# A change to a kernel

A Trainium2 kernel in Tile. Each change is traced through the code before it is run; then its result is given, and at the end why.

## The inputs

From the reference program:

~~~python
D_MODEL = 1024
BATCH = 1
SEQ = 512
DEPTH = 2
N_MIXERS = 2
N_A = (DEPTH + 1) // 2
N_B = DEPTH // 2
D_RNN = 1280
LRU_BLOCKS = 16
LRU_BLOCK_W = D_RNN // LRU_BLOCKS
LRU_C = 8.0
LRU_CONV_W = 4
ATTN_GROUPS = ((128, 1), (512, 4), (2048, 16))
N_GROUPS = len(ATTN_GROUPS)
N_HEADS = 16
HEAD_DIM = D_MODEL // N_HEADS
D_ATTN = N_HEADS * HEAD_DIM
D_FF = 2816
FF_CONV_W = 3
LN_EPS = 1e-5
DN_ALPHA = (2 * DEPTH) ** 0.25
DN_BETA = (8 * DEPTH) ** -0.25
NEG = -1e30
kernel_name = "hybrid_rglru_dilated_attn_encoder"
_drawn_inputs = setup_inputs
def setup_inputs(seed: int = 0) -> dict:
    key = jax.random.key(seed)
    ks = jax.random.split(key, 20)
    f32 = jnp.float32
    nrm = lambda k, shape, scale: jax.random.normal(k, shape, f32) * scale
    u = jax.random.uniform(ks[9], (N_A, 2, D_RNN), f32, 0.9, 0.999)
    a0 = u ** (1.0 / LRU_C)
    return {
        "x": jax.random.normal(ks[0], (BATCH, SEQ, D_MODEL), f32),
        "ln_g": 1.0 + nrm(ks[1], (DEPTH, 2, D_MODEL), 0.02),
        "ln_b": nrm(ks[2], (DEPTH, 2, D_MODEL), 0.02),
        "rg_w_in": nrm(ks[3], (N_A, D_MODEL, 2 * D_RNN), D_MODEL ** -0.5),
        "rg_conv_w": nrm(ks[4], (N_A, LRU_CONV_W, D_RNN), LRU_CONV_W ** -0.5),
        "rg_conv_b": nrm(ks[5], (N_A, D_RNN), 0.01),
        "rg_w_a": nrm(ks[6], (N_A, 2, LRU_BLOCKS, LRU_BLOCK_W, LRU_BLOCK_W), LRU_BLOCK_W ** -0.5),
        "rg_b_a": nrm(ks[7], (N_A, 2, D_RNN), 0.01),
        "rg_w_x": nrm(ks[8], (N_A, 2, LRU_BLOCKS, LRU_BLOCK_W, LRU_BLOCK_W), LRU_BLOCK_W ** -0.5),
        "rg_b_x": nrm(ks[10], (N_A, 2, D_RNN), 0.01),
        "rg_lam": jnp.log(a0) - jnp.log1p(-a0),
        "rg_w_out": nrm(ks[11], (N_A, D_RNN, D_MODEL), DN_BETA * D_RNN ** -0.5),
        "at_w_qkv": nrm(ks[12], (N_B, D_MODEL, N_GROUPS * 3 * D_ATTN), D_MODEL ** -0.5),
        "at_w_o": nrm(ks[13], (N_B, D_ATTN, D_MODEL), DN_BETA * D_ATTN ** -0.5),
        "ff_w_up": nrm(ks[14], (DEPTH, D_MODEL, 2 * D_FF), D_MODEL ** -0.5),
        "ff_conv_w": nrm(ks[15], (DEPTH, FF_CONV_W, D_FF), FF_CONV_W ** -0.5),
        "ff_conv_b": nrm(ks[16], (DEPTH, D_FF), 0.01),
        "ff_w_down": nrm(ks[17], (DEPTH, D_FF, D_MODEL), DN_BETA * D_FF ** -0.5),
    }
def setup_inputs(seed=0):
    import zlib
    import numpy as np
    out = dict(_drawn_inputs(seed))
    spreads = {}
    factors = {'rg_conv_b': 2.672, 'rg_b_a': 64.0, 'rg_b_x': 64.0, 'ff_conv_b': 8.0}
    for name, (base, spread) in spreads.items():
        noise = np.random.default_rng([zlib.crc32(name.encode()), seed]).standard_normal(out[name].shape)
        drawn = base * np.exp(spread * noise) if base else spread * noise
        out[name] = __import__('jax').numpy.asarray(drawn.astype(out[name].dtype))
    for name, factor in factors.items():
        out[name] = (out[name] * factor).astype(out[name].dtype)
    return out
~~~

## The kernel

This version passes the check below. Parts that the changes do not touch are left out, as marked.

~~~python
import math
from collections import deque
from contextlib import ExitStack
import concourse.bass as bass
import concourse.tile as tile
from concourse import mybir
from concourse._compat import with_exitstack
F32 = mybir.dt.float32
F32R = mybir.dt.float32r
I32 = mybir.dt.int32
AF = mybir.ActivationFunctionType
# ... lines 12 to 19 stand in the diff
    def __init__(self, pool, n, prefix):
        self.pool, self.prefix = pool, prefix
        self.free = deque(range(n))
# ... lines 23 to 39 stand in the diff
    KD = D // 128
    NT = S // 128
    DR = rg_w_out.shape[1]
    NR = DR // 128
    DFF = ff_w_down.shape[1]
    NF = DFF // 128
# ... lines 46 to 49 left out
    const = ctx.enter_context(tc.tile_pool(name="const", bufs=1))
    sb = Arena(ctx.enter_context(tc.tile_pool(name="slots", bufs=1)), NSLOT, "s")
    small = ctx.enter_context(tc.tile_pool(name="small", bufs=2))
    ps = Arena(ctx.enter_context(tc.tile_pool(name="ps", bufs=1, space=bass.MemoryType.PSUM)), 8, "b")
    ctx.enter_context(tc.manual_schedule())
    def bank(name):
        return ps.get([128, 512], F32, name)
    def pair(name):
        return sb.get([128, 2, 512], F32R, name)
    def f(ap):
        return ap.bitcast(F32)
# ... lines 61 to 63 left out
    io = const.tile([128, 128], I32, name="io")
    nc.gpsimd.iota(io, pattern=[[1, 128]], base=0, channel_multiplier=-1)
    nc.vector.tensor_scalar(ident, io, 0.0, None, op0=OP.is_equal)
# ... lines 67 to 74 stand in the diff
    def load_rows(name, parts):
        n = sum(p.shape[0] for p in parts)
        raw = const.tile([n, 128], F32, name=name + "r")
# ... lines 78 to 82 left out
    def turn_rows(name, raw, n):
        b = bank("pt")
        nc.tensor.transpose(b[:, :n], raw, ident[:n, :n])
        tab = const.tile([128, n], F32, name=name)
        nc.vector.tensor_copy(tab, b[:, :n])
        ps.put(b)
        return tab
    def rows(ap):
        return ap.rearrange("a (f p) -> (a f) p", p=128)
    loaders = []
    raws, parts, dead = {}, {}, set()
    at = {"load": 0, "split": 0}
    def load_to(i):
        while at["load"] <= min(i, len(loaders) - 1):
            j = at["load"]
            raws[j] = sb.get([128, 1024], F32, "wraw")
            loaders[j](raws[j])
            at["load"] += 1
    def split_to(i):
        while at["split"] <= min(i, len(loaders) - 1):
            j = at["split"]
            load_to(j)
# ... lines 105 to 111 stand in the diff
            at["split"] += 1
    ahead = [AHEAD_DMA, AHEAD_SPLIT]
    def weights(i):
        split_to(i + ahead[1])
        load_to(i + ahead[0])
        return parts[i]
    def done(i):
        for t in parts.pop(i):
            sb.put(t)
    def add_cols(w, c0):
        wv = w.rearrange("(k p) c -> p k c", p=128)
        loaders.append(lambda raw: nc.sync.dma_start(
            raw.rearrange("p (k c) -> p k c", c=128), wv[:, :, c0:c0 + 128]))
    def add_rows(w, k):
        loaders.append(lambda raw: nc.sync.dma_start(raw, w[128 * k:128 * k + 128, :]))
    def add_half(w, c0, hf):
        wv = w.rearrange("(k p) c -> p k c", p=128)
        loaders.append(lambda raw: nc.sync.dma_start(
            raw.rearrange("p (k c) -> p k c", c=256), wv[:, 4 * hf:4 * hf + 4, c0:c0 + 256]))
    def add_gates(t):
        f0 = 128 * t
        moves = []
        for blk in range(f0 // BW, (f0 + 127) // BW + 1):
# ... lines 135 to 139 left out
        def go(raw):
            nc.gpsimd.memset(raw, 0.0)
            v = raw.rearrange("p (d a q c) -> p d a q c", d=2, a=2, q=2)
            for blk, q, r0, r1, tin, c0, c1 in moves:
                for a, w in ((0, rg_w_a), (1, rg_w_x)):
                    nc.sync.dma_start(
                        v[r0 - 128 * tin:r1 - 128 * tin, :, a, q, c0 - f0:c1 - f0],
                        w[0, :, blk, r0 - BW * blk:r1 - BW * blk, c0 - BW * blk:c1 - BW * blk]
                        .rearrange("d r c -> r d c"))
        loaders.append(go)
    def passes(o, lhs, rhs, start, stop, skip=False):
# ... lines 151 to 162 stand in the diff
    def load_ln(l, j):
        g = sb.get([128, D], F32, "lng")
        b = sb.get([128, D], F32, "lnb")
        for t, src in ((g, ln_g), (b, ln_b)):
# ... lines 167 to 170 left out
        st = small.tile([128, 2, 6], F32, name="st")
# ... lines 172 to 182 left out
        nc.vector.scalar_tensor_tensor(xt[t], xt[t], rs, b, op0=OP.mult, op1=OP.add)
    def turn(t):
        for q in range(KD // 4):
            b = bank("tx")
            for k in range(4):
                nc.tensor.transpose(b[:, 128 * k:128 * k + 128], xt[t][:, 128 * (4 * q + k):128 * (4 * q + k) + 128], ident)
            o = (slice(None), slice(4 * q, 4 * q + 4), slice(128 * t, 128 * t + 128))
            bv = b.rearrange("p (k c) -> p k c", c=128)
# ... lines 191 to 196 stand in the diff
        def mm(t, h, k):
            if k == 0:
                bk[t, h] = bank(f"o{t}{h}")
# ... lines 200 to 202 left out
        for k in range(nk - tail):
# ... lines 204 to 207 left out
            done(i0 + k)
            free_lhs(k)
# ... lines 210 to 226 stand in the diff
        bs = [bank(nm) for nm in names]
        for u in range(n):
            cols_unit(bs[u], i0 + u, 0, 256)
        turn(2)
        turn(3)
        for u in range(n):
            cols_unit(bs[u], i0 + u, 256, 512)
        return bs
# ... lines 235 to 241 stand in the diff
            t1 = small.tile([128, 512], F32, name="t1", bufs=2)
            nc.scalar.activation(t1, bg, AF.Identity, bias=tab[:, 3 * NF + fi:3 * NF + fi + 1],
                                 scale=tab[:, NF + fi:NF + fi + 1])
# ... lines 245 to 257 left out
        bs = first_units(i0, 4, ["g0", "v0", "g1", "v1"])
        for fi in range(NF):
            if fi < 2:
# ... lines 261 to 266 stand in the diff
            bv = bank("v")
            cols_unit(bv, i0 + 2 * fi + 1)
            gate(fi, bv)
        load_ln(l, 1)
        token_phase(i0 + 2 * NF, lambda k: (hh[k][:, 0], hh[k][:, 1]), NF, lambda k: sb.put(hh.pop(k)), last)
    def add_ffn(l):
        for fi in range(NF):
            add_cols(ff_w_up[l], DFF + 128 * fi)
# ... lines 275 to 292 stand in the diff
        e = const.tile([128, n2], F32, name="sp_e")
        q = const.tile([128, n2], F32, name="sp_q")
# ... lines 295 to 301 stand in the diff
        nc.vector.tensor_scalar(e, e, 0.0, None, op0=OP.max)
        nc.vector.tensor_scalar(s2, q, 2.0, None, op0=OP.add)
        nc.vector.reciprocal(s2, s2)
# ... lines 305 to 307 left out
        for m in (17, 15, 13, 11, 9, 7, 5, 3, 1):
            nc.vector.tensor_tensor(p8, p8, s2, OP.mult)
            nc.vector.tensor_scalar(p8, p8, 1.0 / m, None, op0=OP.add)
        nc.vector.tensor_tensor(p8, p8, q, OP.mult)
# ... lines 312 to 319 stand in the diff
            u = u32[t][:, t % 2]
            c = lambda k: tab[:, k * NR + t:k * NR + t + 1]
            nc.scalar.activation(u, b, AF.Identity, bias=tab[:, CB + t:CB + t + 1], scale=c(2))
            for k, sh in ((0, -2), (1, -1), (3, 1)):
                d0, d1 = max(0, -sh), 512 - max(0, sh)
                nc.vector.scalar_tensor_tensor(u[:, d0:d1], b[:, d0 + sh:d1 + sh], c(k), u[:, d0:d1],
                                               op0=OP.mult, op1=OP.add)
# ... lines 327 to 430 stand in the diff
        tmp = sb.get([128, 1024], F32, "dtmp")
        for r in range(4):
            q = slice(32 * r, 32 * r + 32)
            it = lambda o, n, base: nc.gpsimd.iota(o, pattern=[[1, n]], base=base, channel_multiplier=-4,
# ... lines 435 to 454 left out
        mi = const.tile([128, 128], I32, name="mi")
        nc.vector.tensor_scalar(mi, io, 3, None, op0=OP.bitwise_and)
# ... lines 457 to 469 stand in the diff
            if which == "q":
                qa = sb.get([128, 2, 512], F32R, "q")
                if g == 0:
                    src = lambda lo, hi: b[lo:hi].rearrange("p (n i r) -> p n r i", n=4, r=4)
                    dst = lambda h, lo, hi: qa[lo:hi, h].rearrange("p (n r i) -> p n r i", n=4, r=4)
# ... lines 475 to 483 left out
            else:
# ... lines 485 to 492 left out
                for h in range(2):
                    a, z = 64 * h, 64 * h + 64
                    o, oz = 64 - a, 128 - a
                    nc.scalar.activation(dst(ka[:, h], a, z), src(a, z), AF.Copy)
                    nc.scalar.activation(dst(ka[:, h], o, oz), src(a, z), AF.Copy)
# ... lines 498 to 549 stand in the diff
            nc.vector.tensor_scalar(st[:, w, 0, h, :], st[:, w, 0, h, :], 0.125, None, op0=OP.mult)
            for b in range(4):
                nc.scalar.activation(P[:, b, :], P[:, b, :], AF.Exp, bias=st[:, w, 0, h, b:b + 1], scale=0.125,
                                     accum_out=st[:, w, 1, h, b:b + 1])
        def merge(p):
            st = stats[p]
            sx = small.tile([128, 2, 2, 4], F32, name="sx")
            ss = small.tile([128, 2, 2, 4], F32, name="ss")
# ... lines 558 to 593 stand in the diff
            else:
# ... lines 595 to 603 stand in the diff
            hq = 2 * (p % 2) + h
            def v(g, c):
# ... lines 606 to 611 left out
            for n in range(2):
                nc.tensor.matmul(ov0, v(0, s), pt[:, n, 0:256].rearrange("p (b r i) -> p r b i", b=2, r=4),
                                 start=(s == 0 and n == 0), stop=False, skip_group_check=True)
                for g in (1, 2):
                    nc.tensor.matmul(ov[:, s, :], v(g, s), pt[:, n, 128 + 128 * g:256 + 128 * g],
# ... lines 617 to 638 stand in the diff
            for z in range(2):
                V[g, z] = sb.get([128, 2, 512], F32R, f"V{g}")
            for t in range(4):
                b = bank("v")
                for k in range(KD):
                    w = wv[k // 4]
                    if g == 0 and t == 0:
                        lhs = [e[:, k, :] for e in ends]
                    else:
# ... lines 648 to 653 stand in the diff
                if g == 0:
                    dst = V[g, t // 2][:, t % 2]
                else:
                    if t % 2 == 0:
                        st = sb.get([128, 2, 512], F32R, "vst")
                    dst = st[:, t % 2]
                dv = dst.rearrange("p (h z d) -> p h z d", h=4, z=2)
                src = b[:, :256].rearrange("p (h d) -> p h d", h=4)
                nc.scalar.activation(dv[:, :, 0, :], src, AF.Copy)
                nc.vector.tensor_tensor(dv[:, :, 1, :], src, f(dv[:, :, 0, :]), OP.subtract)
# ... lines 664 to 670 stand in the diff
            for xx in (xhi, xlo):
                e = sb.get([128, KD, 128], F32R, "ends")
                nc.gpsimd.tensor_copy(e[:, :, 0:64], f(xx[:, :, 0:64]))
                nc.gpsimd.tensor_copy(e[:, :, 64:128], f(xx[:, :, 448:512]))
# ... lines 675 to 744 stand in the diff
def kernel(**inputs):
# ... lines 746 to 752 left out
    for name in _INS:
        a = _np.ascontiguousarray(inputs[name])
        arrays[f"in_{name}_dram"] = a
        args.append(nc.dram_tensor(f"in_{name}_dram", a.shape, _mybir.dt.from_np(a.dtype), kind="ExternalInput").ap())
    for i, (shape, dtype) in enumerate(_OUTS):
        dt = _mybir.dt.from_np(_np.dtype(dtype))
        args.append(nc.dram_tensor(f"out_{i}_dram", shape, dt, kind="ExternalOutput").ap())
# ... lines 760 to 764 left out
~~~

## The check

Each version is built for the chip and then run in the instruction-level simulator with its race detector on. The run must end, and the outputs must be finite and agree with the reference within bounds. A version can fail by a data race, a semaphore race, a deadlock, NaN or inf, wrong values, a read of memory that it has not written, or a refusal by the build. The simulator fills memory that was never written with NaN and refuses most reads of bytes that still belong to an earlier tile. Tile gives a tile its slot at its first write; tiles of one tag take their slots in the order in which the code first writes them, while other ready work may be reordered; a deadlock over slots is found when the kernel is built. The race detector takes semaphore waits and drains, with what follows from them, as order. Queue order serves between TensorE's matmuls and transposes, except in the row-tile case below; on another engine it does not order a compute instruction's write after an earlier compute instruction's read, whatever the distance. It also counts as data races, when nothing orders them, two engines on one PSUM bank and 32-partition quadrant, reads included; two matmuls from different row tiles of one tiling mode into one bank and quadrant; and two Pool instructions in which different Q7 cores both read or both write the same 16 partitions, the cores being counted from each operand's start partition. A wait on an engine's compute instruction covers its earlier compute instructions. Most reads of SBUF or PSUM bytes last written under another tensor's name are refused, padding included.

## Change 1, to the kernel above

~~~diff
--- before.py
+++ after.py
@@ -12,8 +12,8 @@
 OP = mybir.AluOpType
 AX = mybir.AxisListType
 BIG = 1e33
-NSLOT = 39
-TAIL = 4
+NSLOT = 40
+TAIL = 6
 AHEAD_DMA = 4
 AHEAD_SPLIT = 2
 class Arena:
@@ -23,17 +23,18 @@
         self.of = {}
         self.low = n
     def get(self, shape, dtype, name):
+        assert self.free, (self.prefix, name, sorted(x[2] for x in self.of.values()))
         i = self.free.popleft()
         self.low = min(self.low, len(self.free))
         t = self.pool.tile(shape, dtype, name=name, tag=f"{self.prefix}{i}", bufs=1)
-        self.of[id(t)] = (i, t)
+        self.of[id(t)] = (i, t, name)
         return t
     def put(self, t):
         self.free.append(self.of.pop(id(t))[0])
 @with_exitstack
 def encoder(ctx: ExitStack, tc: tile.TileContext, x, ln_g, ln_b, rg_w_in, rg_conv_w, rg_conv_b,
             rg_w_a, rg_b_a, rg_w_x, rg_b_x, rg_lam, rg_w_out, at_w_qkv, at_w_o, ff_w_up,
-            ff_conv_w, ff_conv_b, ff_w_down, out, dbg=None):
+            ff_conv_w, ff_conv_b, ff_w_down, out):
     nc = tc.nc
     DEPTH = ln_g.shape[0]
     S, D = x.shape[1], x.shape[2]
@@ -67,8 +68,8 @@
     mhalf = const.tile([128, 1], F32, name="mhalf")
     nc.vector.memset(mhalf, -0.5)
     xt = []
-    def load_x():
-        for t in range(NT):
+    def load_x(ts=range(4)):
+        for t in ts:
             a = sb.get([128, D], F32, f"x{t}")
             nc.sync.dma_start(a, x[0, 128 * t:128 * t + 128, :])
             xt.append(a)
@@ -105,7 +106,10 @@
             raw = raws.pop(j)
             hi = sb.get([128, 1024], F32R, "whi")
             lo = sb.get([128, 1024], F32R, "wlo")
-            nc.scalar.activation(hi, raw, AF.Copy)
+            if j % 2 and j < 3 * NR:
+                nc.vector.tensor_copy(hi, raw)
+            else:
+                nc.scalar.activation(hi, raw, AF.Copy)
             nc.vector.tensor_tensor(lo, raw, f(hi), OP.subtract)
             sb.put(raw)
             parts[j] = (hi, lo)
@@ -151,12 +155,26 @@
         for n, (a, b) in enumerate(((0, 0), (0, 1), (1, 0))):
             nc.tensor.matmul(o, lhs[a], rhs[b], start=start and n == 0, stop=stop and n == 2,
                              skip_group_check=skip)
+    queues = []
+    later = deque()
+    clock, free_at = [0], [0]
+    def tick():
+        clock[0] += 1
+        while later and later[0][0] <= clock[0]:
+            later.popleft()[1]()
+        if clock[0] >= free_at[0]:
+            for q in queues:
+                if q and q[0][0](clock[0]):
+                    q.popleft()[1]()
+                    free_at[0] = clock[0] + 2
+                    return
     def cols_unit(b, i, s0=0, s1=S):
         w = weights(i)
         wv = [v.rearrange("p (k c) -> p k c", c=128) for v in w]
         for k in range(KD):
             passes(b[:, s0:s1], [v[:, k, :] for v in wv], [xhi[:, k, s0:s1], xlo[:, k, s0:s1]],
                    k == 0, k == KD - 1)
+            tick()
         if s1 == S:
             done(i)
     lnt = {}
@@ -191,6 +209,14 @@
             nc.scalar.activation(xhi[o], bv, AF.Copy)
             nc.vector.tensor_tensor(xlo[o], bv, f(xhi[o]), OP.subtract)
             ps.put(b)
+    def finish(t, banks, i1, last):
+        if not last:
+            if t >= 2:
+                turn(t - 2)
+            split_to(i1 + t)
+        layer_norm(t, banks)
+        if last:
+            nc.sync.dma_start(out[0, 128 * t:128 * t + 128, :], xt[t])
     def token_phase(i0, lhs, nk, free_lhs, last=False):
         bk = {}
         tail = min(TAIL, nk)
@@ -210,17 +236,14 @@
         for t in range(NT):
             for h in range(2):
                 for k in range(nk - tail, nk):
-                    weights(i0 + k)
+                    if t == 0 and h == 0:
+                        weights(i0 + k)
                     mm(t, h, k)
             if t == NT - 1:
                 for k in range(nk - tail, nk):
                     done(i0 + k)
                     free_lhs(k)
-            layer_norm(t, [bk[t, 0], bk[t, 1]])
-            if last:
-                nc.sync.dma_start(out[0, 128 * t:128 * t + 128, :], xt[t])
-            elif t >= 2:
-                turn(t - 2)
+            finish(t, [bk[t, 0], bk[t, 1]], i0 + nk, last)
         sb.put(lnt["g"])
         sb.put(lnt["b"])
     def first_units(i0, n, names):
@@ -235,7 +258,7 @@
     def split_pair(dst, src, eng_hi=None):
         nc.scalar.activation(dst[:, 0], src, AF.Copy)
         nc.vector.tensor_tensor(dst[:, 1], src, f(dst[:, 0]), OP.subtract)
-    def ffn(l, i0, tab, last):
+    def ffn(l, i0, tab, last, between=None):
         hh = {}
         state = {}
         def conv(fi, bg):
@@ -261,6 +284,8 @@
                 conv(fi, bs[2 * fi])
                 gate(fi, bs[2 * fi + 1])
                 continue
+            if fi == 6 and between:
+                between()
             bg = bank("g")
             cols_unit(bg, i0 + 2 * fi)
             conv(fi, bg)
@@ -275,18 +300,28 @@
             add_cols(ff_w_up[l], 128 * fi)
         for k in range(NF):
             add_rows(ff_w_down[l], k)
-    SUBS = ((0, 1, 2), (3, 4), (5, 6, 7), (8, 9))
+    SUBS = (2, 5, 7, 9)
+    LEAD = 4
+    DL = (8, 10, 3)
+    EARLY = 7
+    GELU = (9,)
+    RGA = [6, 4]
     def add_rglru():
+        for t in range(LEAD):
+            add_cols(rg_w_in[0], DR + 128 * t)
         for t in range(NR):
-            add_cols(rg_w_in[0], DR + 128 * t)
-        for sub in SUBS:
-            for t in sub:
-                add_gates(t)
-            for t in sub:
+            add_gates(t)
+            if t + LEAD < NR:
+                add_cols(rg_w_in[0], DR + 128 * (t + LEAD))
+            if t < EARLY:
                 add_cols(rg_w_in[0], 128 * t)
+        for t in range(EARLY, NR):
+            add_cols(rg_w_in[0], 128 * t)
         for k in range(NR):
             add_rows(rg_w_out[0], k)
-    def rglru(i0, tab):
+    def rglru(i0, raw):
+        b0 = first_units(i0, 2, ["u0", "u1"])
+        tab = turn_rows("rgt", *raw)
         CB, BA, BX, LM = 4 * NR, 5 * NR, 7 * NR, 9 * NR
         n2 = 2 * NR
         lam = tab[:, LM:LM + n2]
@@ -295,7 +330,6 @@
         s2 = const.tile([128, n2], F32, name="sp_s2")
         n8 = const.tile([128, n2], F32, name="sp_n8")
         p8 = const.tile([128, n2], F32, name="sp_p8")
-        n16 = const.tile([128, n2], F32, name="sp_n16")
         nc.vector.tensor_scalar(e, lam, -1.0, None, op0=OP.mult)
         nc.vector.tensor_tensor(q, lam, e, OP.max)
         nc.scalar.activation(q, q, AF.Exp, scale=-1.0)
@@ -312,8 +346,7 @@
         nc.vector.scalar_tensor_tensor(p8, p8, 2.0, e, op0=OP.mult, op1=OP.add)
         nc.vector.tensor_scalar(p8, p8, 8.0, None, op0=OP.mult)
         nc.vector.tensor_scalar(n8, p8, -1.0, None, op0=OP.mult)
-        nc.vector.tensor_scalar(n16, p8, -2.0, None, op0=OP.mult)
-        u32, uhl, xs = {}, {}, {}
+        u32, uhl, sides = {}, {}, {}
         def conv(t, b):
             if t % 2 == 0:
                 u32[t] = u32[t + 1] = sb.get([128, 2, 512], F32, "u32")
@@ -327,104 +360,156 @@
             ps.put(b)
             uhl[t] = pair("u")
             split_pair(uhl[t], u)
+            if t:
+                make_side(t - 1)
         def side(t):
             if t % 5 == 0:
                 return uhl[t + 1], False
             if t % 5 == 4:
                 return uhl[t - 1], False
-            v = pair("side")
-            nc.gpsimd.tensor_copy(v[0:64], f(uhl[t + 1][0:64]))
-            nc.gpsimd.tensor_copy(v[64:128], f(uhl[t - 1][64:128]))
-            return v, True
-        i = i0
-        b0 = first_units(i, 2, ["u0", "u1"])
+            return sides.pop(t), True
+        def make_side(t):
+            if 0 < t % 5 < 4:
+                sides[t] = v = pair("side")
+                nc.vector.tensor_copy(v[0:64], f(uhl[t + 1][0:64]))
+                nc.vector.tensor_copy(v[64:128], f(uhl[t - 1][64:128]))
+        r, ii, th, y = {}, {}, {}, {}
+        it = iter(range(i0, i0 + 3 * NR))
+        ahead[:] = RGA
+        def u_unit(t):
+            b = bank("u")
+            cols_unit(b, next(it))
+            conv(t, b)
+        def g_unit(t):
+            sd, own = side(t)
+            i = next(it)
+            v = [w.rearrange("p (m q c) -> p m q c", m=4, q=2) for w in weights(i)]
+            r[t] = sb.get([128, 2, 512], F32, "r")
+            ii[t] = sb.get([128, 2, 512], F32, "i")
+            th[t] = sb.get([128, 2, 512], F32, "th")
+            for m in range(4):
+                b = bank("gate")
+                for qq, uu in ((0, uhl[t]), (1, sd)):
+                    passes(b, [w[:, m, qq, :] for w in v], [uu[:, 0], uu[:, 1]], qq == 0, qq == 1)
+                    tick()
+                d = m // 2
+                dst, bias = ((r[t], BA), (ii[t], BX))[m % 2]
+                nc.scalar.activation(dst[:, d], b, AF.Sigmoid, bias=tab[:, bias + d * NR + t:bias + d * NR + t + 1])
+                ps.put(b)
+                if m % 2 == 0:
+                    nc.scalar.activation(th[t][:, d], r[t][:, d], AF.Tanh, scale=p8[:, d * NR + t:d * NR + t + 1])
+            done(i)
+            if own:
+                sb.put(sd)
+            u = u32[t][:, t % 2]
+            nc.gpsimd.tensor_tensor(ii[t], ii[t], u[:, None, :].to_broadcast([128, 2, 512]), OP.mult)
+            if t % 2:
+                sb.put(u32[t])
+            if t:
+                sb.put(uhl[t - 1])
+            if t == NR - 1:
+                sb.put(uhl[t])
+        def decay(sub):
+            e2 = {}
+            for t in sub:
+                e2[t] = sb.get([128, 2, 512], F32, "e2")
+                for d in range(2):
+                    c = d * NR + t
+                    nc.scalar.activation(r[t][:, d], r[t][:, d], AF.Exp, scale=n8[:, c:c + 1])
+                nc.gpsimd.tensor_tensor(e2[t], r[t], r[t], OP.mult)
+            for t in sub:
+                nc.vector.scalar_tensor_tensor(th[t], e2[t], 1.0, th[t], op0=OP.add, op1=OP.mult)
+                sb.put(e2[t])
+            def root():
+                for t in sub:
+                    nc.scalar.activation(th[t], th[t], AF.Sqrt)
+            def scan(t):
+                h = th[t]
+                nc.vector.tensor_tensor(h, h, ii[t], OP.mult)
+                sb.put(ii[t])
+                nc.vector.tensor_tensor_scan(h[:, 0], r[t][:, 0], h[:, 0], 0.0, OP.mult, OP.add)
+                nc.vector.tensor_tensor_scan(h[:, 1, ::-1], r[t][:, 1, ::-1], h[:, 1, ::-1], 0.0, OP.mult, OP.add)
+                nc.gpsimd.tensor_tensor(h[:, 0], h[:, 0], h[:, 1], OP.add)
+                sb.put(r[t])
+            now = clock[0]
+            later.append((now + DL[0], root))
+            for n, t in enumerate(sub):
+                later.append((now + DL[1] + DL[2] * n, lambda t=t: scan(t)))
+            if sub[-1] in GELU:
+                lo = done_y[0]
+                ts = range(lo, sub[0])
+                done_y[0] = sub[0]
+                later.append((now + DL[1] + DL[2] * len(sub), lambda: gelu(ts)))
+                for n, t in enumerate(ts):
+                    later.append((now + DL[1] + DL[2] * (len(sub) + n) + 3, lambda t=t: product(t)))
+        ga = {}
+        done_y = [0]
+        def y_unit(t):
+            b = bank("gb")
+            cols_unit(b, next(it))
+            if t % 2 == 0:
+                ga[t] = ga[t + 1] = sb.get([128, 2, 512], F32, "ga")
+            nc.scalar.activation(ga[t][:, t % 2], b, AF.Copy)
+            ps.put(b)
+        def gelu(ts):
+            for t in ts:
+                nc.scalar.activation(ga[t][:, t % 2], ga[t][:, t % 2], AF.Gelu_apprx_tanh)
+        def product(t):
+            g = ga[t][:, t % 2]
+            nc.vector.tensor_tensor(g, g, th[t][:, 0], OP.mult)
+            sb.put(th[t])
+            y[t] = pair("y")
+            split_pair(y[t], g)
+            if t % 2:
+                sb.put(ga[t])
+        next(it), next(it)
+        for t in range(NT):
+            sb.put(xt[t])
         conv(0, b0[0])
         conv(1, b0[1])
-        for t in range(2, NR):
-            b = bank("u")
-            cols_unit(b, i + t)
-            conv(t, b)
-        i += NR
-        for t in range(NT):
-            sb.put(xt[t])
-        y = {}
-        for sub in SUBS:
-            r, ii, th = {}, {}, {}
-            for t in sub:
-                sd, own = side(t)
-                hi, lo = weights(i)
-                v = [w.rearrange("p (m q c) -> p m q c", m=4, q=2) for w in (hi, lo)]
-                r[t] = sb.get([128, 2, 512], F32, "r")
-                ii[t] = sb.get([128, 2, 512], F32, "i")
-                for m in range(4):
-                    b = bank("gate")
-                    for qq, uu in ((0, uhl[t]), (1, sd)):
-                        passes(b, [w[:, m, qq, :] for w in v], [uu[:, 0], uu[:, 1]], qq == 0, qq == 1)
-                    d = m // 2
-                    dst, bias = ((r[t], BA), (ii[t], BX))[m % 2]
-                    nc.scalar.activation(dst[:, d], b, AF.Sigmoid, bias=tab[:, bias + d * NR + t:bias + d * NR + t + 1])
-                    ps.put(b)
-                done(i)
-                i += 1
-                if own:
-                    sb.put(sd)
-                th[t] = sb.get([128, 2, 512], F32, "th")
-                for d in range(2):
-                    nc.scalar.activation(th[t][:, d], r[t][:, d], AF.Tanh, scale=p8[:, d * NR + t:d * NR + t + 1])
-                u = u32[t][:, t % 2]
-                nc.gpsimd.tensor_tensor(ii[t], ii[t], u[:, None, :].to_broadcast([128, 2, 512]), OP.mult)
-                if t % 2:
-                    sb.put(u32[t])
-            for t in range(sub[0], sub[-1] + 1):
-                pass
-            gb = {}
-            for n, t in enumerate(sub):
-                gb[t] = bank("gb")
-                cols_unit(gb[t], i)
-                i += 1
-                if n == 0:
-                    for tt in sub:
-                        e2 = sb.get([128, 2, 512], F32, "e2")
-                        for d in range(2):
-                            c = d * NR + tt
-                            nc.scalar.activation(e2[:, d], r[tt][:, d], AF.Exp, scale=n16[:, c:c + 1])
-                            nc.scalar.activation(r[tt][:, d], r[tt][:, d], AF.Exp, scale=n8[:, c:c + 1])
-                        nc.vector.scalar_tensor_tensor(th[tt], e2, 1.0, th[tt], op0=OP.add, op1=OP.mult)
-                        sb.put(e2)
-            for t in sub:
-                nc.scalar.activation(th[t], th[t], AF.Sqrt)
-                nc.vector.tensor_tensor(th[t], th[t], ii[t], OP.mult)
-                sb.put(ii[t])
-                nc.vector.tensor_tensor_scan(th[t][:, 0], r[t][:, 0], th[t][:, 0], 0.0, OP.mult, OP.add)
-                nc.vector.tensor_tensor_scan(th[t][:, 1, ::-1], r[t][:, 1, ::-1], th[t][:, 1, ::-1], 0.0, OP.mult, OP.add)
-                nc.vector.tensor_tensor(th[t][:, 0], th[t][:, 0], th[t][:, 1], OP.add)
-            for t in sub:
-                g = r[t][:, 0]
-                nc.scalar.activation(g, gb[t], AF.Gelu_apprx_tanh)
-                ps.put(gb[t])
-                nc.vector.tensor_tensor(g, g, th[t][:, 0], OP.mult)
-                y[t] = pair("y")
-                split_pair(y[t], g)
-                sb.put(th[t])
-                sb.put(r[t])
-            if sub[-1] % 5 == 4:
-                for t in range(sub[-1] - 4, sub[-1] + 1):
-                    sb.put(uhl[t])
+        for t in range(2, LEAD):
+            u_unit(t)
+        pend = []
+        for t in range(NR):
+            g_unit(t)
+            pend.append(t)
+            if t in SUBS:
+                decay(pend)
+                pend = []
+            if t + LEAD < NR:
+                u_unit(t + LEAD)
+            if t < EARLY:
+                y_unit(t)
+        for t in range(EARLY, NR):
+            y_unit(t)
+        while later:
+            tick()
+        gelu(range(done_y[0], NR))
+        for t in range(done_y[0], NR):
+            product(t)
+        i = next(it, i0 + 3 * NR)
         xt.clear()
         load_x()
         load_ln(0, 0)
         token_phase(i, lambda k: (y[k][:, 0], y[k][:, 1]), NR, lambda k: sb.put(y.pop(k)))
+    ORDER = [u for c in range(4) for u in (("qk", 2 * c), ("qk", 2 * c + 1), ("v", c))]
+    def add_wo(w, k, h):
+        loaders.append(lambda raw: nc.sync.dma_start(
+            raw.rearrange("p (k c) -> p k c", c=512),
+            w[128 * k:128 * k + 256, 512 * h:512 * h + 512].rearrange("(k p) c -> p k c", p=128)))
     def add_attention():
-        for c in range(4):
-            for p in (2 * c, 2 * c + 1):
-                for g in range(3):
-                    add_cols(at_w_qkv[0], 3 * D * g + 128 * p)
-                    add_cols(at_w_qkv[0], 3 * D * g + D + 128 * p)
+        for kind, n in ORDER:
             for g in range(3):
-                for hf in range(2):
-                    add_half(at_w_qkv[0], 3 * D * g + 2 * D + 256 * c, hf)
-        for k in range(KD):
-            add_rows(at_w_o[0], k)
+                if kind == "qk":
+                    add_cols(at_w_qkv[0], 3 * D * g + 128 * n)
+                    add_cols(at_w_qkv[0], 3 * D * g + D + 128 * n)
+                else:
+                    for hf in range(2):
+                        add_half(at_w_qkv[0], 3 * D * g + 2 * D + 256 * n, hf)
+        for h in range(2):
+            for k in range(0, KD, 2):
+                add_wo(at_w_o[0], k, h)
+    dist = []
     def distances():
         d0 = const.tile([128, 3, 256], F32, name="d0")
         d12 = const.tile([128, 2, 128], F32, name="d12")
@@ -457,13 +542,12 @@
         nc.vector.tensor_scalar(tmp[:, :128], mi, 0.0, BIG, op0=OP.is_gt, op1=OP.mult)
         nc.vector.tensor_tensor(d12[:, 1, :], d12[:, 1, :], tmp[:, :128], OP.add)
         sb.put(tmp)
-        return d0, d12
+        dist.extend((d0, d12))
     def attention(i0, d0, d12):
         slopes = [2.0 ** (-8.0 * (h + 1) / H) for h in range(H)]
         qk, P0, P12, V = {}, {}, {}, {}
         o32, ohl = {}, {}
         stats = {}
-        todo = deque()
         def cls(b, lo=0, hi=128):
             return b[lo:hi].rearrange("p (j r) -> p r j", r=4)
         def evac(p, g, which, b):
@@ -498,52 +582,71 @@
                     nc.vector.tensor_tensor(dst(kl, a, z), src(a, z), f(dst(ka[:, h], a, z)), OP.subtract)
                 qk[p, g, "k"] = (ka, kl)
             ps.put(b)
-        def score(p, g):
-            qa = qk.pop((p, g, "q"))
-            ka, kl = qk.pop((p, g, "k"))
-            if g == 0:
-                stats[p] = small.tile([128, 2, 2, 2, 4], F32, name="stats", bufs=2)
-                P0[p] = [sb.get([128, 4, 256], F32, "P0") for h in range(2)]
-                P12[p] = [sb.get([128, 4, 2, 128], F32, "P12") for h in range(2)]
+        scores, values = deque(), deque()
+        queues.extend((scores, values))
+        def after(n):
+            t = clock[0] + n
+            return lambda now: now >= t
+        def keys(t, lo, hi, blk):
+            st = {0: (0, 64), 3: (320, 64)}.get(blk, (128 * blk - 64, 128))
+            s = t[lo:hi]
+            return bass.AP(tensor=s.tensor, offset=s.offset + st[0], ap=[list(s.ap[0]), [st[1], 2], [1, 128]])
+        def score0(p, h, half):
+            qa, (ka, kl) = qk[p, 0, "q"], qk[p, 0, "k"]
+            hs = slice(64 * h, 64 * h + 64)
+            sl = -8.0 * slopes[2 * p + h]
+            if half == 0:
+                if h == 0:
+                    stats[p] = small.tile([128, 2, 2, 2, 4], F32, name="stats", bufs=2)
+                P0[p, h] = sb.get([128, 4, 256], F32, "P0")
+            b = bank("s0")
+            for z in range(2):
+                blk = 2 * half + z
+                o = b[:, 256 * z:256 * z + 256].rearrange("p (a c) -> p a c", a=2)
+                js = slice(128 * blk, 128 * blk + 128)
+                nc.tensor.matmul(o, qa[:, h, js], keys(ka[:, h], 0, 128, blk), start=True, stop=False)
+                nc.tensor.matmul(o, qa[hs, h, js], keys(kl, 64 * h, 64 * h + 64, blk), start=False, stop=True)
+            for z in range(2):
+                blk = 2 * half + z
+                nc.vector.scalar_tensor_tensor(
+                    P0[p, h][:, blk, :], d0[:, (0, 1, 1, 2)[blk], :], sl, b[:, 256 * z:256 * z + 256],
+                    op0=OP.mult, op1=OP.add)
+            ps.put(b)
+            if half:
+                softmax(p, h, 0, P0[p, h])
+                if h:
+                    drop(p, 0)
+        def score12(p, h, g):
+            qa, (ka, kl) = qk[p, g, "q"], qk[p, g, "k"]
+            hs = slice(64 * h, 64 * h + 64)
+            if g == 1:
+                P12[p, h] = sb.get([128, 4, 2, 128], F32, "P12")
+            b = bank("s12")
+            for r in range(4):
+                c = slice(128 * r, 128 * r + 128)
+                nc.tensor.matmul(b[:, c], qa[:, h, c], ka[:, h, c], start=True, stop=False)
+                nc.tensor.matmul(b[:, c], qa[hs, h, c], kl[hs, c], start=False, stop=True)
+            nc.vector.scalar_tensor_tensor(
+                P12[p, h][:, :, g - 1, :], d12[:, g - 1:g, :].to_broadcast([128, 4, 128]), -8.0 * slopes[2 * p + h],
+                b.rearrange("p (r c) -> p r c", r=4), op0=OP.mult, op1=OP.add)
+            ps.put(b)
+            if g == 2:
+                softmax(p, h, 1, P12[p, h].rearrange("p r g c -> p r (g c)"))
+            if h:
+                drop(p, g)
+                if g == 2:
+                    merge(p)
+        def drop(p, g):
+            for t in (qk.pop((p, g, "q")),) + qk.pop((p, g, "k")):
+                sb.put(t)
+        def push_scores(p, g):
+            ready = after(9)
             for h in range(2):
-                hs = slice(64 * h, 64 * h + 64)
-                sl = -8.0 * slopes[2 * p + h]
                 if g == 0:
-                    def keys(t, lo, hi, blk):
-                        st = {0: (0, 64), 3: (320, 64)}.get(blk, (128 * blk - 64, 128))
-                        s = t[lo:hi]
-                        return bass.AP(tensor=s.tensor, offset=s.offset + st[0],
-                                       ap=[list(s.ap[0]), [st[1], 2], [1, 128]])
                     for half in range(2):
-                        b = bank("s0")
-                        for z in range(2):
-                            blk = 2 * half + z
-                            o = b[:, 256 * z:256 * z + 256].rearrange("p (a c) -> p a c", a=2)
-                            js = slice(128 * blk, 128 * blk + 128)
-                            nc.tensor.matmul(o, qa[:, h, js], keys(ka[:, h], 0, 128, blk), start=True, stop=False)
-                            nc.tensor.matmul(o, qa[hs, h, js], keys(kl, 64 * h, 64 * h + 64, blk), start=False, stop=True)
-                            nc.vector.scalar_tensor_tensor(
-                                P0[p][h][:, blk, :], d0[:, (0, 1, 1, 2)[blk], :], sl, b[:, 256 * z:256 * z + 256],
-                                op0=OP.mult, op1=OP.add)
-                        ps.put(b)
-                    softmax(p, h, 0, P0[p][h])
+                        scores.append((ready, lambda h=h, half=half: score0(p, h, half)))
                 else:
-                    b = bank("s12")
-                    for r in range(4):
-                        c = slice(128 * r, 128 * r + 128)
-                        nc.tensor.matmul(b[:, c], qa[:, h, c], ka[:, h, c], start=True, stop=False)
-                        nc.tensor.matmul(b[:, c], qa[hs, h, c], kl[hs, c], start=False, stop=True)
-                    nc.vector.scalar_tensor_tensor(
-                        P12[p][h][:, :, g - 1, :], d12[:, g - 1:g, :].to_broadcast([128, 4, 128]), sl,
-                        b.rearrange("p (r c) -> p r c", r=4), op0=OP.mult, op1=OP.add)
-                    ps.put(b)
-                    if g == 2:
-                        softmax(p, h, 1, P12[p][h].rearrange("p r g c -> p r (g c)"))
-            sb.put(qa)
-            sb.put(ka)
-            sb.put(kl)
-            if g == 2:
-                merge(p)
+                    scores.append((ready, lambda h=h: score12(p, h, g)))
         def softmax(p, h, w, P):
             st = stats[p]
             nc.vector.tensor_reduce(st[:, w, 0, h, :], P, axis=AX.X, op=OP.max, negate=True)
@@ -558,36 +661,55 @@
             sc = small.tile([128, 2, 4], F32, name="sc")
             M = small.tile([128, 2, 4], F32, name="M")
             R = small.tile([128, 2, 4], F32, name="R")
-            for b in range(4):
-                for r in range(4):
-                    nc.gpsimd.tensor_copy(sx[32 * r:32 * r + 32, :, :, b], st[32 * b:32 * b + 32, 1, :, :, r])
-            nc.vector.tensor_tensor(M, st[:, 0, 0], sx[:, 0], OP.min)
-            nc.vector.tensor_tensor(ss[:, 0], M, st[:, 0, 0], OP.subtract)
-            nc.vector.tensor_tensor(ss[:, 1], M, sx[:, 0], OP.subtract)
-            nc.scalar.activation(ss, ss, AF.Exp)
-            nc.vector.tensor_tensor(M, ss[:, 0], st[:, 0, 1], OP.mult)
-            nc.vector.tensor_tensor(R, ss[:, 1], sx[:, 1], OP.mult)
-            nc.vector.tensor_tensor(R, R, M, OP.add)
-            nc.vector.reciprocal(R, R)
-            nc.vector.tensor_tensor(ss, ss, R[:, None].to_broadcast([128, 2, 2, 4]), OP.mult)
-            for b in range(4):
-                for r in range(4):
-                    nc.gpsimd.tensor_copy(sc[32 * b:32 * b + 32, :, r], ss[32 * r:32 * r + 32, 1, :, b])
-            for h in range(2):
+            def gather():
                 for b in range(4):
-                    nc.vector.tensor_scalar(P0[p][h][:, b, :], P0[p][h][:, b, :], ss[:, 0, h, b:b + 1], None, op0=OP.mult)
-                    pv = P12[p][h][:, b].rearrange("p g c -> p (g c)")
-                    nc.vector.tensor_scalar(pv, pv, sc[:, h, b:b + 1], None, op0=OP.mult)
-            for h in range(2):
-                for s in range(4):
-                    todo.append((p, h, s))
-        ob = {}
+                    for r in range(4):
+                        nc.gpsimd.tensor_copy(sx[32 * r:32 * r + 32, :, :, b], st[32 * b:32 * b + 32, 1, :, :, r])
+            def joint_max():
+                nc.vector.tensor_tensor(M, st[:, 0, 0], sx[:, 0], OP.min)
+                nc.vector.tensor_tensor(ss[:, 0], M, st[:, 0, 0], OP.subtract)
+                nc.vector.tensor_tensor(ss[:, 1], M, sx[:, 0], OP.subtract)
+                nc.scalar.activation(ss, ss, AF.Exp)
+            def joint_sum():
+                nc.vector.tensor_tensor(M, ss[:, 0], st[:, 0, 1], OP.mult)
+                nc.vector.tensor_tensor(R, ss[:, 1], sx[:, 1], OP.mult)
+                nc.vector.tensor_tensor(R, R, M, OP.add)
+                nc.vector.reciprocal(R, R)
+                nc.vector.tensor_tensor(ss, ss, R[:, None].to_broadcast([128, 2, 2, 4]), OP.mult)
+                for b in range(4):
+                    for r in range(4):
+                        nc.gpsimd.tensor_copy(sc[32 * b:32 * b + 32, :, r], ss[32 * r:32 * r + 32, 1, :, b])
+            def scale(h, w):
+                for b in range(4):
+                    if w == 0:
+                        nc.vector.tensor_scalar(P0[p, h][:, b, :], P0[p, h][:, b, :], ss[:, 0, h, b:b + 1], None, op0=OP.mult)
+                    else:
+                        pv = P12[p, h][:, b].rearrange("p g c -> p (g c)")
+                        nc.vector.tensor_scalar(pv, pv, sc[:, h, b:b + 1], None, op0=OP.mult)
+            now = clock[0]
+            for dt, fn in ((8, gather), (14, joint_max), (18, joint_sum), (24, lambda: scale(0, 0)),
+                           (25, lambda: scale(0, 1)), (27, lambda: scale(1, 0)), (28, lambda: scale(1, 1))):
+                later.append((now + dt, fn))
+            steps = [(h, s) for h in range(2) for s in range(4)]
+            t0 = clock[0] + 31
+            turned = {}
+            def push_turn(n):
+                def go():
+                    pv_turn(p, *steps[n])
+                    turned[n] = clock[0]
+                values.append((lambda now: now >= t0 and vdone[0] >= p // 2, go))
+            def push_prod(n):
+                values.append((lambda now: now >= turned[n] + 7, lambda: pv_prod(p, *steps[n])))
+            for n in range(8):
+                push_turn(n)
+                if n:
+                    push_prod(n - 1)
+            push_prod(7)
+        ob, pts = {}, {}
         vdone = [-1]
-        def pv_step():
-            if not todo or todo[0][0] // 2 > vdone[0]:
-                return False
-            p, h, s = todo.popleft()
-            A, B = P0[p][h], P12[p][h]
+        def pv_turn(p, h, s):
+            assert vdone[0] == p // 2
+            A, B = P0[p, h], P12[p, h]
             tb = bank("tP")
             if s == 0:
                 src = (A[:, 0, 0:128], A[:, 3, 128:256])
@@ -595,9 +717,15 @@
                 src = (A[:, s - 1, 128:256], A[:, s, 0:128])
             for n, a in enumerate(src + (B[:, s, 0, :], B[:, s, 1, :])):
                 nc.tensor.transpose(tb[:, 128 * n:128 * n + 128], a, ident)
-            pt = pair("pt")
-            split_pair(pt, tb)
+            pts[h, s] = pair("pt")
+            split_pair(pts[h, s], tb)
             ps.put(tb)
+            if s == 3:
+                sb.put(A)
+                sb.put(B)
+        def pv_prod(p, h, s):
+            assert vdone[0] == p // 2
+            pt = pts.pop((h, s))
             if s == 0:
                 ob[h] = bank("oT")
             o = ob[h]
@@ -617,22 +745,24 @@
                                      start=False, stop=(s == 3 and n == 1 and g == 2), skip_group_check=True)
             sb.put(pt)
             if s == 3:
-                sb.put(A)
-                sb.put(B)
-                if h == 0:
-                    o32[p] = sb.get([128, 512], F32, "o32")
+                if h == 0 and p % 2 == 0:
+                    o32[p] = o32[p + 1] = sb.get([128, 2, 512], F32, "o32")
                 t = small.tile([128, 512], F32, name="ot", bufs=1)
                 nc.scalar.activation(t[0:64], o[64:128], AF.Copy)
-                nc.vector.tensor_tensor(o32[p][64 * h:64 * h + 64], o[0:64], t[0:64], OP.add)
+                nc.vector.tensor_tensor(o32[p][64 * h:64 * h + 64, p % 2], o[0:64], t[0:64], OP.add)
                 ps.put(o)
-                if h == 1:
-                    ohl[p] = pair("ohl")
-                    src = o32[p].rearrange("p (r j) -> p j r", r=4)
-                    dv = [ohl[p][:, z].rearrange("p (j r) -> p j r", r=4) for z in range(2)]
-                    nc.scalar.activation(dv[0], src, AF.Copy)
-                    nc.vector.tensor_tensor(dv[1], src, f(dv[0]), OP.subtract)
-                    sb.put(o32.pop(p))
-            return True
+                heads[0] += 1
+        heads = [0]
+        def split_heads(p):
+            while heads[0] < 2 * p + 2:
+                tick()
+            ohl[p] = pair("ohl")
+            src = o32[p][:, p % 2].rearrange("p (r j) -> p j r", r=4)
+            dv = [ohl[p][:, z].rearrange("p (j r) -> p j r", r=4) for z in range(2)]
+            nc.scalar.activation(dv[0], src, AF.Copy)
+            nc.vector.tensor_tensor(dv[1], src, f(dv[0]), OP.subtract)
+            if p % 2:
+                sb.put(o32[p])
         def v_unit(c, g, i):
             wa, wb = weights(i), weights(i + 1)
             wv = [[w.rearrange("p (k c) -> p k c", c=256) for w in ws] for ws in (wa, wb)]
@@ -648,6 +778,8 @@
                         t0 = 128 * t - (64 if g == 0 else 0)
                         lhs = [xhi[:, k, t0:t0 + 128], xlo[:, k, t0:t0 + 128]]
                     passes(b[:, :256], lhs, [v[:, k % 4, :] for v in w], k == 0, k == KD - 1)
+                    if k % 2:
+                        tick()
                 if t == 3:
                     done(i)
                     done(i + 1)
@@ -664,7 +796,7 @@
                 ps.put(b)
                 if g:
                     for r in range(4):
-                        nc.gpsimd.dma_start(V[g, r // 2][32 * t:32 * t + 32, r % 2], dst[r::4])
+                        nc.sync.dma_start(f(V[g, r // 2][32 * t:32 * t + 32, r % 2]), f(dst)[r::4])
                     if t % 2:
                         sb.put(st)
         def wrap():
@@ -675,70 +807,96 @@
                 ends.append(e)
         ends = []
         i = i0
-        wait = deque()
-        for c in range(4):
-            n = 0
-            for p in (2 * c, 2 * c + 1):
-                for g in range(3):
+        for kind, n in ORDER:
+            for g in range(3):
+                if kind == "qk":
                     for which in "qk":
-                        if c == 0 and n == 0:
-                            fb = first_units(i, 2, ["q", "k"])
-                            wrap()
-                        if c == 0 and n < 2:
-                            b = fb[n]
+                        if n == 0 and g < 2:
+                            if g == 0 and which == "q":
+                                fb = first_units(i, 4, ["q", "k", "q", "k"])
+                                wrap()
+                            b = fb.pop(0)
                         else:
                             b = bank("qk")
                             cols_unit(b, i)
-                        evac(p, g, which, b)
+                        evac(n, g, which, b)
                         i += 1
-                        n += 1
-                        if wait and wait[0][0] <= i:
-                            score(*wait.popleft()[1])
-                        for _ in range(2 if n % 3 == 0 else 1):
-                            pv_step()
-                    wait.append((i + 1, (p, g)))
-            while pv_step():
-                pass
-            for g in range(3):
-                if c:
-                    for z in range(2):
-                        sb.put(V[g, z])
-                v_unit(c, g, i)
-                i += 2
-                if wait:
-                    score(*wait.popleft()[1])
-            vdone[0] = c
+                    push_scores(n, g)
+                else:
+                    if n:
+                        for z in range(2):
+                            sb.put(V[g, z])
+                    if n and g == 0:
+                        assert not values or vdone[0] == n - 1 and len(values) <= 32, len(values)
+                    v_unit(n, g, i)
+                    i += 2
+                    if g == 2:
+                        vdone[0] = n
         load_ln(1, 0)
-        while todo:
-            pv_step()
+        for e in ends:
+            sb.put(e)
+        lhs = lambda k, t: [ohl[k][:, z, 128 * t:128 * t + 128] for z in range(2)]
+        bk = {}
+        def proj(t, h, k):
+            w = [v.rearrange("p (k c) -> p k c", c=512)[:, k % 2] for v in parts[i + 4 * h + k // 2]]
+            if k == 0:
+                bk[t, h] = bank(f"o{t}{h}")
+            passes(bk[t, h], lhs(k, t), w, k == 0, k == KD - 1)
+        for k in range(KD):
+            weights(i + k // 2)
+            if k == 0:
+                split_heads(0)
+                split_heads(1)
+            elif k + 1 < KD - 2:
+                split_heads(k + 1)
+            if k not in ohl:
+                split_heads(k)
+            for t in range(NT):
+                proj(t, 0, k)
+                tick()
+            if k % 2:
+                done(i + k // 2)
+        split_to(i + 7)
+        for t in range(NT):
+            for k in range(KD):
+                proj(t, 1, k)
+            if t == NT - 1:
+                for k in range(KD):
+                    sb.put(ohl.pop(k))
+                for z in range(4):
+                    done(i + 4 + z)
+            finish(t, [bk[t, 0], bk[t, 1]], i + 8, False)
         for g in range(3):
             for z in range(2):
                 sb.put(V[g, z])
-        for e in ends:
-            sb.put(e)
-        token_phase(i, lambda k: (ohl[k][:, 0], ohl[k][:, 1]), KD, lambda k: sb.put(ohl.pop(k)))
+        sb.put(lnt["g"])
+        sb.put(lnt["b"])
+        queues.clear()
     add_rglru()
     add_ffn(0)
     n_attn = len(loaders)
     add_attention()
     n_ff1 = len(loaders)
     add_ffn(1)
-    load_x()
     rg_raw = load_rows("rgp", [rg_conv_w[0].rearrange("k (f p) -> (k f) p", p=128), rows(rg_conv_b),
                                rows(rg_b_a[0]), rows(rg_b_x[0]), rows(rg_lam[0])])
     ff_raw = [load_rows(f"ffp{l}", [rows(ff_conv_w[l]), rows(ff_conv_b[l:l + 1])]) for l in range(DEPTH)]
+    load_x((0,))
+    load_to(0)
+    load_x((1,))
+    load_to(1)
+    load_x((2, 3))
     load_to(2)
-    rg_tab = turn_rows("rgt", *rg_raw)
+    turn(0)
+    split_to(0)
+    turn(1)
+    rglru(0, rg_raw)
+    ahead[:] = [AHEAD_DMA, AHEAD_SPLIT]
     ff_tab = [turn_rows(f"fft{l}", *ff_raw[l]) for l in range(DEPTH)]
-    turn(0)
-    turn(1)
-    rglru(0, rg_tab)
-    if dbg == 1: return dump(nc, xt, out)
-    ffn(0, 5 * NR - NR, ff_tab[0], False)
-    d0, d12 = distances()
+    ffn(0, 4 * NR, ff_tab[0], False, distances)
+    d0, d12 = dist
     attention(n_attn, d0, d12)
     ffn(1, n_ff1, ff_tab[1], True)
-    print("least free slots", sb.low)
 _INS = ['x', 'ln_g', 'ln_b', 'rg_w_in', 'rg_conv_w', 'rg_conv_b', 'rg_w_a', 'rg_b_a', 'rg_w_x', 'rg_b_x',
         'rg_lam', 'rg_w_out', 'at_w_qkv', 'at_w_o', 'ff_w_up', 'ff_conv_w', 'ff_conv_b', 'ff_w_down']
 _OUTS = [((1, 512, 1024), 'float32')]
~~~

### Trace

**1. Hunks in order.**
- `NSLOT` 39→40, `TAIL` 4→6. `Arena.get` gains an assert, `load_x` takes a range, and odd early splits go to VectorE.
- New `queues`, `later`, `tick()`. `cols_unit` ticks once per k.
- `finish`; `token_phase` uses it. `ffn` calls `between` at fi == 6.
- RG-LRU: new loader order, sides copied on VectorE, squares and adds on GpSimd, scans and gelus deferred by clock.
- `at_w_o` is loaded in halves. Scores, merge and PV become queued closures. V moves by `nc.sync.dma_start` under an F32 view.
- New attention driver, output projection and prologue; `n16` is gone.

**2. Space.** The slots grow to 40 × 4096 = 163840 B. If `xhi`/`xlo` (allocation not printed) are two 16384 B tiles, the sum is 196608. `d0` and `d12` add 4096, `ident`/`io`/`mi` 1536, three raw tables 1536, tabs 1144, five `sp_` tiles 400: 205320. `t1` twice and `ot` add 6144: 211464. Printed small statistics add roughly 800, about 212260 of about 212,800 B. Several allocations are unseen, so the total is tight but shows no overflow.

**3. Does the loader order match consumption?** Loaders: u0..u3; then per t gate t, u(t+4), y(t) for t<7; then y7..y9. Consumption takes `first_units` u0,u1, `next(it)` twice, `u_unit` 2,3, then `g_unit(t)`, `u_unit(t+4)`, `y_unit(t)`. The first trip takes 4, 5, 6 on both sides. The total is 30, plus 10 row loaders = 40 = `4 * NR`. The orders agree.

**4. Are the side tiles alive?** `make_side(t)` runs in `conv(t+1)`. For t=3 that is `conv(4)`, after `g_unit(0)`, and it reads `uhl[4]` and `uhl[2]`. `uhl[2]` is put only in `g_unit(3)`. For t=8, `conv(9)` follows `g_unit(5)`, and `uhl[7]` is put in `g_unit(8)`. All live.

**5. Does the deferred gelu meet its input?** The decay after t=9 schedules `gelu(range(0, 8))` at now+10+6 = now+16. `y_unit(7)` takes ticks 1..8 and copies into `ga[7]`; tick 16 is the last of `y_unit(8)`. `ga[7]` is written by then. Scans fall at now+10 and now+13. Products begin at now+19, after the gelu. `done_y` leaves 8 and 9 for the tail. The algebra also holds: r becomes exp(-p8·r) after the tanh was taken, and `e2` is its square.

**6. Is the HWDGE move legal?** `nc.sync.dma_start(f(V[...]), f(dst)[r::4])` has F32 on both sides. The Trainium skill's DMA page says a float32r destination always casts and that casts need GpSimd; the F32 views avoid this. The source bytes were already produced through an F32R output. No refusal is shown.

**7. Banks at attention start.** `first_units(i, 4, ...)` holds four banks plus one for `turn`. The queues are empty, and `fb.pop(0)` serves g = 0 and 1 as loaders i..i+3. The fit is within eight.

**8. Can PV work of one chunk outlive its V tiles?** `v_unit(n, g, i)` is preceded by `sb.put(V[g, z])` and then does `V[g, z] = sb.get(...)`. Previous-chunk products read V through the dictionary when they run. Their last chance is the qk phase of chunk n: 2 pairs × 3 groups × 2 units × 8 ticks = 96 ticks. The queue grants one item every 2 ticks (`free_at[0] = clock[0] + 2`), with scores first.

**9. The clock by hand, n=1.** Let 0 be the end of `v_unit(0, 2)`, when `vdone[0]` becomes 0. Values hold p=0 and p=1, 16 items each: T0,T1,P0,T2,P1,...,T7,P6,P7. Pair 1 merged near −37, so its t0 is near −6 and it is ready. A product needs `turned[n] + 7`.
- p=0: T0@1, T1@3, P0@8, T2@10, P1@12, T3@14, P2@17, T4@19, P3@21, T5@23.
- Scores (2,0), pushed at 16 and ready at 25: four at 25, 27, 29, 31.
- P4@33, T6@35, P5@37, T7@39. Scores (2,1), pushed at 32 and ready at 41: 41, 43. P6@45, P7@47.
- p=1: T0@49, T1@51, P0@56. Scores (2,2), ready at 57: 58, 60. T2@62, P1@64, T3@66, P2@69, T4@71.
- Scores (3,0), pushed at 64 and ready at 73: 73, 75, 77, 79. P3@81, T5@83, P4@85, T6@87.
- Scores (3,1), pushed at 80 and ready at 89: 89, 91. P5@93, T7@95.

At tick 96 `free_at` is 97, so nothing runs. The qk phase ends with P6 and P7 of p=1 still queued.

**10. Does an assertion stop this?** `assert not values or vdone[0] == n - 1 and len(values) <= 32`: `vdone[0]` is 0 = n−1, and values hold 2 leftovers plus 16 from p=2, which is 18. It passes. It does not distinguish old products from new turns. In `pv_prod`, `assert vdone[0] == p // 2` is 0 == 0 and also passes. Neither guards the tiles.

**11. What the leftovers read.** For n=1, g=0, `V[0,0]` and `V[0,1]` are put and replaced by new tiles before `for t in range(4)`. The first t ticks at k=1, 3, 5, 7, clocks 97..100. At 97 P6 (h=1, s=2) runs `nc.tensor.matmul(ov0, v(0, s), ...)`; at 99 P7 runs with s=3. The first write of the new `V[0,0]`, `dst = V[g, t // 2][:, t % 2]` with `nc.scalar.activation(dv[:, :, 0, :], ...)`, comes after the k loop, past clock 100. `V[0,1]` is written only from t=2. The index body of `v` is not printed, but `V[0, z]` holds nothing but the new tiles here, so any group-0 value read meets an unwritten tile.

**12. Could unseen ticks rescue it?** `evac` has no printed `tick`, and `weights` has none. Printed tick calls in the qk phase are only those in `cols_unit`. Two more items need four more ticks, and none is shown.

**13. Other places.** Score banks are now read only after both z halves are written. The projection halves index `4 * h + k // 2`, matching `add_wo`. `split_heads` waits by ticking until `heads` counts suffice.

**14. Weighing.** The space sum is tight but unproven. The certain fault, independent of engine timing because the clock is a trace-time count, is the late pair of products in chunk 1. They take V tiles that have been allocated but not written. The forecast is a refused read of unwritten tile data. A slot-wait deadlock from the same read, or wrong values, is less likely.

Verdict before the run: it reads memory that it has not written, or goes out of bounds (chance of passing: 14 in 100).

### Result

The version read memory that it had not written, or went out of bounds.

~~~text
RuntimeError: Attempt to read data for sbuf tensor V0_6746 (id: 708) accessed memory that's potentially conflicting with
  - wlo_6469 (line 29, id: 679)
~~~

## Trying a fix

Steps 9 and 11 found it. `V0_6746` is likely the new `V[0, z]` that late P6 reads, in a slot that `wlo_6469` last held. One slip: P7 needs `turned[7] + 7` = 102, not 99. Chunk n-1's products must finish, `heads[0]` reaching `4 * n`, before its V is replaced.

~~~diff
--- before.py
+++ after.py
@@ -825,4 +825,6 @@
                 else:
                     if n:
+                        while heads[0] < 4 * n:
+                            tick()
                         for z in range(2):
                             sb.put(V[g, z])
~~~

Each chunk has two pairs of two heads, so `heads[0] >= 4 * n` proves that every older product was emitted. In chunk 1 this takes six ticks, 97 to 102. New turns stay behind `vdone`; the loop ends once the older products, which stand ahead of them in `values`, have run, and it allocates no V early. Scores of the next pair come a few ticks earlier against the value unit; their P tiles are already held. A race hidden behind this stop is the larger risk. Chance of passing: 76 in 100.

The patched version passed the check.

The run confirms that holding the rebinding until older products are emitted removes the refusal; it does not show the forecast six ticks, and the patched version was not run on a chip. The patch cures the fault. It gives up the overlap of chunk 0's last two products with chunk 1's first value unit. The try guesses that the tile named was P6's operand; no left-out line is changed.

## Why change 1 failed

The rule that decides the case is in the kernel: `pv_prod` looks up `V[g, z]` when its queued closure runs, not when the closure is pushed. An old product must therefore run before `sb.put(V[g, z])` and the next `sb.get` rebind the key. Before the change, `while pv_step():` ran all the older chunk's products ahead of that rebinding and left only work of the new chunk in the queue. The refusal is the simulator's. A chip would multiply by leftover bytes and give wrong attention output; this follows from the code and is not run.

The trace in hindsight. Steps 8 to 11 decided it, and the cause is the real one. Some statements are false.
- Step 11, "at 99 P7 runs with s=3": T7 runs at 95, so P7 waits for 95 + 7 = 102. That falls in the t=1 loop, after the t=0 evacuation wrote part of `V[0, 0]`. `V[0, 1]`, written only from t=2, is still wholly unwritten then, as it is for P6 at 97.
- Step 12, "Two more items need four more ticks": they need six, to tick 102.

The 96 ticks, the 18 queued items and the 211464 bytes recount correctly. Steps 2 and 11 leaned on unprinted allocations and the unprinted body of `v`; step 12 on unprinted parts of `evac`. The results settle that the build fitted the space. That the patched version passes with only a wait before the rebinding bears out that no unseen tick had drained the queue in time.

To carry over. When a change turns a drain loop into closures released by a trace-time clock, count the ticks before each buffer is put and rebound, with every delay included, and check that no queued closure still looks the buffer up by its old key.
